# A change to a kernel

A Trainium2 kernel in Tile. Each change is traced through the code before it is run; then its result is given, and at the end why.

## The inputs

From the reference program:

~~~python
D_MODEL = 1024
BATCH = 1
SEQ = 512
DEPTH = 1
D_CONV = 1024
CONV_K = 31
D_RNN = 1280
LRU_HEADS = 16
LRU_BLOCK = D_RNN // LRU_HEADS
LRU_CONV_K = 4
LRU_C = 8.0
D_FF = ((int(math.ceil(8 * D_MODEL / 3)) + 255) // 256) * 256
IN_SPLITS = (2 * D_CONV, D_RNN, D_RNN, D_MODEL, D_MODEL)
D_IN = sum(IN_SPLITS)
EPS = 1e-6
kernel_name = "hybrid_conformer_conv_rglru_gated_block"
_drawn_inputs = setup_inputs
def setup_inputs(seed: int = 0) -> dict:
    key = jax.random.key(seed)
    ks = jax.random.split(key, 32)
    f32 = jnp.float32
    L = DEPTH
    def nrm(k, shape, fan_in, scale=1.0):
        return jax.random.normal(k, shape, f32) * (scale * fan_in ** -0.5)
    def small(k, shape, s=0.02):
        return jax.random.normal(k, shape, f32) * s
    x = jax.random.normal(ks[0], (BATCH, SEQ, D_MODEL), f32)
    a0 = jax.random.uniform(ks[16], (L, D_RNN), f32, 0.9, 0.999)
    lru_lambda = jnp.log(a0) - jnp.log1p(-a0)
    return {
        "x": x,
        "norm1_g": 1.0 + small(ks[1], (L, D_MODEL)),
        "w_in": nrm(ks[2], (L, D_MODEL, D_IN), D_MODEL),
        "b_in": small(ks[3], (L, D_IN)),
        "conv_dw_w": nrm(ks[4], (L, CONV_K, D_CONV), CONV_K),
        "conv_dw_b": small(ks[5], (L, D_CONV)),
        "conv_ln_g": 1.0 + small(ks[6], (L, D_CONV)),
        "conv_ln_b": small(ks[7], (L, D_CONV)),
        "conv_w_out": nrm(ks[8], (L, D_CONV, D_MODEL), D_CONV),
        "conv_b_out": small(ks[9], (L, D_MODEL)),
        "lru_conv_w": nrm(ks[10], (L, LRU_CONV_K, D_RNN), LRU_CONV_K),
        "lru_conv_b": small(ks[11], (L, D_RNN)),
        "lru_wa": nrm(ks[12], (L, LRU_HEADS, LRU_BLOCK, LRU_BLOCK), LRU_BLOCK),
        "lru_ba": small(ks[13], (L, D_RNN)),
        "lru_wx": nrm(ks[14], (L, LRU_HEADS, LRU_BLOCK, LRU_BLOCK), LRU_BLOCK),
        "lru_bx": small(ks[15], (L, D_RNN)),
        "lru_lambda": lru_lambda,
        "lru_w_out": nrm(ks[17], (L, D_RNN, D_MODEL), D_RNN),
        "w_mix_out": nrm(ks[18], (L, D_MODEL, D_MODEL), D_MODEL),
        "norm2_g": 1.0 + small(ks[19], (L, D_MODEL)),
        "ffn_w1": nrm(ks[20], (L, D_MODEL, D_FF), D_MODEL),
        "ffn_w3": nrm(ks[21], (L, D_MODEL, D_FF), D_MODEL),
        "ffn_w2": nrm(ks[22], (L, D_FF, D_MODEL), D_FF),
        "norm_f_g": 1.0 + small(ks[23], (D_MODEL,)),
    }
def setup_inputs(seed=0):
    import zlib
    import numpy as np
    out = dict(_drawn_inputs(seed))
    spreads = {}
    factors = {'norm1_g': 5.179,
     'b_in': 2.971,
     'conv_dw_b': 16.362,
     'conv_ln_g': 40.078,
     'conv_ln_b': 42.212,
     'conv_b_out': 30.379,
     'lru_conv_b': 11.073,
     'lru_ba': 41.321,
     'lru_bx': 35.742,
     'norm2_g': 16.303,
     'norm_f_g': 24.489}
    for name, (base, spread) in spreads.items():
        noise = np.random.default_rng([zlib.crc32(name.encode()), seed]).standard_normal(out[name].shape)
        drawn = base * np.exp(spread * noise) if base else spread * noise
        out[name] = __import__('jax').numpy.asarray(drawn.astype(out[name].dtype))
    for name, factor in factors.items():
        out[name] = (out[name] * factor).astype(out[name].dtype)
    return out
~~~

## The kernel

This version passes the check below. Parts that the changes do not touch are left out, as marked.

~~~python
from contextlib import ExitStack
import concourse.bass as bass
import concourse.tile as tile
from concourse import mybir
from concourse.masks import make_identity
from concourse._compat import with_exitstack
F32 = mybir.dt.float32
F32R = mybir.dt.float32r
AF = mybir.ActivationFunctionType
ALU = mybir.AluOpType
P = 128
T = 512
D = 1024
DC = 1024
DR = 1280
DF = 2816
KC = 31
KL = 4
EPS = 1e-6
LRU_C = 8.0
NH, HB = 16, 80
NT = T // P
ND = D // P
NR = DR // P
NF = DF // P
SLOTS, SHORT, GATES = 59, 5, 6
RAW = 4
HL = 5
AHEAD = 4
WARM = 14
FEW, MANY = 32, 112
LAG = 12
STARTED = ((0, 2, 4), (5, 7, 9, 10))
BEGUN = tuple(k for ks in STARTED for k in ks)
ADDED = tuple(k for k in BEGUN if k)
WIDE = tuple(range(1, 11))
APART = (("b21", 9), ("b21", 10))
SUMS_FROM, SUMS_AHEAD = 7, 3
GATES_AT = 6
SEED_AT = 4
LATE_FIRST, LATE_AHEAD = 4, 2
SUMS_AT, SUMS_STEP, SUMS_LAG, STORE_LAG = 4, 3, 2, 4
ROWS = [
    ("norm1_g", 8), ("lru_lambda", 10), ("b_in", 52), ("lru_ba", 10), ("lru_bx", 10),
    ("conv_dw_b", 8), ("conv_ln_g", 8), ("conv_ln_b", 8), ("conv_b_out", 8), ("lru_conv_b", 10),
    ("norm2_g", 8), ("lru_conv_w", 40), ("conv_dw_w", 248),
]
N_FIRST = 5
def gate_pieces():
    out = []
    for j in range(5):
        lo, hi = P * j, P * (j + 1)
        heads = range(lo // HB, (hi - 1) // HB + 1)
        main, runs, blocks, at = [], [], [], 0
        for h in heads:
            c0, c1 = max(lo, HB * h), min(hi, HB * (h + 1))
            main.append((c0 - lo, c1 - c0, c0 - lo, c1 - c0, h, c0 - HB * h, c0 - HB * h))
            for r0, r1 in ((HB * h, c0), (c1, HB * (h + 1))):
                if r1 > r0:
                    assert r0 // P == (r1 - 1) // P
                    runs.append((at, r1 - r0, r0 // P, r0 % P))
                    blocks.append((at, r1 - r0, c0 - lo, c1 - c0, h, r0 - HB * h, c0 - HB * h))
                    at += r1 - r0
        assert at == (112 if j % 2 else FEW)
        out.append((main, runs, blocks))
    return out
@with_exitstack
def tile_block(ctx, tc, a, out):
    nc = tc.nc
    pool = lambda name, bufs, **k: ctx.enter_context(tc.tile_pool(name=name, bufs=bufs, **k))
    consts = pool("consts", 1)
    raws = pool("raws", RAW)
    hls = pool("hls", HL)
    wsums = pool("wsums", 2)
    psum = pool("psum", 6, space=bass.MemoryType.PSUM)
    psum2 = pool("psum2", 2, space=bass.MemoryType.PSUM)
    def tiles(tag, bufs):
        p_ = pool(tag, bufs)
        return lambda name, dtype=F32: p_.tile([P, T], dtype, tag=tag, name=name)
    longt, shortt, gatet = tiles("long", SLOTS), tiles("short", SHORT), tiles("gate", GATES)
    def pairt(name, dtype=F32R):
        return longt(f"{name}h", dtype), longt(f"{name}l", dtype)
    def bank(name):
        return psum.tile([P, T], F32, tag="mm", name=name)
    def bank2(name):
        return psum2.tile([P, T], F32, tag="cv", name=name)
    vec, act, pe, pool_e = nc.vector, nc.scalar, nc.tensor, nc.gpsimd
    newest = {}
    def sub(eng, o, x, y):
        return eng.tensor_tensor(out=o, in0=x, in1=y, op=ALU.subtract)
    def split_to(h, l, full, eng, copy=act.copy):
        copy(h, full)
        if eng is vec and "tie" in newest:
            with tc.issue_after(newest["tie"]):
                last = sub(eng, l, full, h.bitcast(F32))
        else:
            last = sub(eng, l, full, h.bitcast(F32))
        if eng is pool_e:
            newest["sub"] = last.ins
        return h, l, last
    def split(name, full, eng, p_=None, copy=act.copy):
        p_ = p_ or pairt(name)
        return split_to(*p_, full, eng, copy)[:2]
    chunks = []
    held = {}
    emitted = [0]
    def wchunk(key, src, kt, cols, where="hl", lo=pool_e, after=None):
        chunks.append((key, src, kt, cols, where, lo, after))
    class Later:
        def tensor_tensor(self, **operands):
            self.operands = operands
    class InHalves:
        def tensor_tensor(self, out, in0, in1, op):
            for cs in (slice(0, T), slice(T, 2 * T)):
                last = pool_e.tensor_tensor(out=out[:, cs], in0=in0[:, cs], in1=in1[:, cs], op=op)
            return last
    def emit_chunk(copy=act.copy, lo_by=None):
        if emitted[0] == GATES_AT:
            load_gates()
        key, src, kt, cols, where, lo, after = chunks[emitted[0]]
# ... lines 121 to 125 left out
        else:
            raw = raws.tile([P, 1024], F32, tag="raw", name=f"raw_{key}")
# ... lines 128 to 140 left out
        elif where != "long":
            hl = hls.tile([P, 2, 1024], F32R, tag="hl", name=f"hl_{key}")
# ... lines 143 to 151 left out
    def emit_to(n, copy=act.copy, lo_by=None):
        while emitted[0] < min(len(chunks), n):
            emit_chunk(copy, lo_by)
    def weights(key, ahead=AHEAD):
        i = next(i for i, c in enumerate(chunks) if c[0] == key)
        emit_to(i + 1 + ahead)
        return held.pop(key)
    w_in = a["w_in"][0].rearrange("(k p) n -> p k n", p=P)
    def w_in_chunk(m):
        wchunk(f"in{m}", w_in[:, :, m * P : (m + 1) * P], ND, P)
    GLU, RX, RG, GA, GB = 0, 16, 26, 36, 44
    pieces = gate_pieces()
    dram = ctx.enter_context(tc.tile_pool(name="dram", bufs=1, space=bass.MemoryType.DRAM))
    both = dram.tile([DR, 2 * HB], F32, tag="both", name="both")
    gate_rows = both.rearrange("r (g n) -> r g n", g=2)
    def load_gates():
      with tc.issue_after(newest["load"]):
        for gi, name in enumerate(("lru_wa", "lru_wx")):
            nc.sync.dma_start(gate_rows[:, gi, :], a[name][0].rearrange("h r n -> (h r) n"))
# ... lines 171 to 173 left out
        def load(raw):
            pool_e.memset(raw[:, :512], 0.0)
            v = gate_view(raw[:, :512])
            for ei, blk in ((0, main), (1, blocks)):
                for r, nr, c, ncol, h, hr, hc in blk:
                    at_ = HB * (h + 8 * (j // 5)) + hr
                    nc.sync.dma_start(v[r : r + nr, :, ei, c : c + ncol], gate_rows[at_ : at_ + nr, :, hc : hc + ncol])
        def below(rv, h):
            if j % 5 % 2 == 0:
                x, y_ = (gate_view(v)[:, :, 1, :] for v in (rv, h))
                vec.tensor_copy(y_[FEW : 2 * FEW], x[:FEW])
                sub(pool_e, y_[2 * FEW : 3 * FEW], x[:FEW], y_[:FEW].bitcast(F32))
        wchunk(f"gate{j}", load, 1, 512, after=below)
    ORDER = """u0 u1 rx0 rx1 gb0 rx2 u2 g0 rx3 gb1 g1 u3 rx4 g2 gb2 r0 r1 u4 g3 rx5 rg0 g4 rx6 rg1 r2 r3 u5 g5 rx7
        gb3 rg2 rx8 g6 rg3 u6 r4 r5 g7 rx9 gb4 rg4 u7 g8 r6 r7 rg5 gb5 g9 rg6 gb6 r8 r9 rg7 gb7 ga0 rg8 ga1 rg9
        ga2 ga3 ga4 ga5 ga6 ga7""".split()
    ORDER = [(t.rstrip("0123456789"), int(t.lstrip("abcdefghijklmnopqrstuvwxyz"))) for t in ORDER]
# ... lines 191 to 200 left out
        for hf in range(2):
# ... lines 202 to 205 left out
    class Quartered:
        def __init__(self, name, w, kh, lo, parts=()):
# ... lines 208 to 210 left out
            self.sums = [dram.tile([P, len(kept) * T], F32, tag=f"{name}s_{k}", name=f"{name}s_{k}") for k in range(kh)]
            self.at = {}
            def quarter(n, k):
                if n[0] == "t":
                    return self.sums_at(n, k)
                i, h = int(n[1]) - 1, int(n[2]) - 1
                return w[:, k + kh * i, h * T : (h + 1) * T]
            def chunk(key, of):
                def load(raw_t):
                    for i, q in enumerate(of):
                        nc.sync.dma_start(raw_t[:, i * T : (i + 1) * T], quarter(*q))
                for i, q in enumerate(of):
                    self.at[q] = (f"{name}{key}", i)
                wchunk(f"{name}{key}", load, len(of), T, lo=lo)
# ... lines 225 to 231 left out
        def sums_at(self, n, k, c0=0, c1=T):
            at = T * [n_ for n_ in ("t2", "t1", "t4", "t3") if n_ not in self.parts].index(n)
            return self.sums[k][:, at + c0 : at + c1]
        def order(self):
            return [j for k in range(self.kh) for j in (k, k + self.kh)]
        def get(self, k, *names, ahead=AHEAD):
            out = []
            for n in names:
                if n in self.parts:
                    out.append(self.parts[n][k])
                    continue
                key, i = self.at[n, k]
                if key not in self.loaded:
                    self.loaded[key] = weights(key, ahead)
                h, l = self.loaded[key]
                out.append((h[:, i, :], l[:, i, :]))
            return out
        loaded = {}
        def make_sums(self, k):
            q = [raws.tile([P, 1024], F32, tag="raw", name=f"{self.name}ws{k}_{i}") for i in range(2)]
# ... lines 252 to 266 left out
    KF = NF // 2
    def f_quarter(n, k, w_, c0, c1):
        c, j = 4 * (int(n[1]) - 1), k + KF * (int(n[2]) - 1)
        return w_[:, c + c0 : c + c1, j * P : (j + 1) * P]
    f_raw = {}
    def f_load(n, k, raw=None):
        if raw is None:
            p_, tag = (wsums, "wsum") if n in ("b12", "b22") else (raws, "raw")
            raw = p_.tile([P, 1024], F32, tag=tag, name=f"raw_f{n}_{k}")
        for i, w_ in enumerate((w1, w3)):
            nc.sync.dma_start(raw[:, i * T : (i + 1) * T].rearrange("p (k n) -> p k n", k=4), f_quarter(n, k, w_, 0, 4))
        f_raw[n, k] = raw
    def f_sum(n, k):
        o, x = {"t1": ("b12", "b11"), "t2": ("b12", "b22"), "t3": ("b11", "t2"), "t4": ("b21", "t2")}[n]
        q, y = f_raw[o, k], f_raw[x, k]
        if n == "t3":
            sub(vec, q, y, q)
        elif n == "t4" and k in ADDED:
            pool_e.dma_start(out=q, in_=y, accum_op=ALU.add)
        else:
            vec.tensor_tensor(out=q, in0=q, in1=y, op=ALU.add)
        f_raw[n, k] = q
    def f_chunk(n, k):
        again = k in BEGUN
# ... lines 291 to 304 left out
        def after(rv, h):
            if n == "t1":
                f_sum("t2", k)
                f_sum("t3", k)
            if n == ("t1" if k in ADDED else "b22") and again:
                f_sum("t4", k)
            elif n == "b21" and not again:
                f_sum("t4", k)
# ... lines 313 to 317 left out
    F_PAIRS = list(range(KF))
    F_ORDER = []
    for k, before in zip(F_PAIRS, [None] + F_PAIRS):
# ... lines 321 to 327 left out
    def make_out_sums():
# ... lines 329 to 331 left out
        while todo or sums_due:
# ... lines 333 to 335 left out
            if todo and n >= SUMS_AT and (n - SUMS_AT) % SUMS_STEP == 0:
                k, c = todo.pop(0)
                raw = wsums.tile([P, 1024], F32, tag="wsum", name=f"ows{k}_{c}")
# ... lines 339 to 344 left out
                def sums(raw=raw, k=k, c=c):
                    q11, q12, q21, q22 = (raw[:, 256 * m : 256 * m + 256] for m in range(4))
                    with tc.issue_after(newest["sub"]):
                        sub(pool_e, q22, q22, q12)
                        sub(pool_e, q12, q12, q11)
                        pool_e.tensor_tensor(out=q11, in0=q22, in1=q11, op=ALU.add)
                        sub(pool_e, q21, q21, q11)
                def store(raw=raw, k=k, c=c):
                    with tc.issue_after(newest["load"]):
                        nc.sync.dma_start(
                            outq.sums[k][:, :].rearrange("p (m n) -> p m n", m=4)[:, :, c : c + 256],
                            raw.rearrange("p (m n) -> p m n", m=4),
                        )
# ... lines 358 to 361 left out
    x2_kept = [[dram.tile([P, T], F32, tag=f"x2k{t}{h}", name=f"x2k{t}{h}") for h in range(2)] for t in range(NT)]
    n_rows = sum(n for _, n in ROWS)
    n_first = sum(n for _, n in ROWS[:N_FIRST])
    par = consts.tile([P, n_rows], F32, name="par")
    starts = (0, ROWS[0][1], n_first)
    def row_at(c):
        b = sum(c >= s_ for s_ in starts) - 1
        return b + (c - starts[b]) // P, (c - starts[b]) % P
    at, col, parts = 0, {}, []
# ... lines 371 to 381 left out
    def load_rows(i):
        lo, m, src = parts[i]
        b, r = row_at(lo)
        nc.sync.dma_start(rowt[b][r : r + m, :P], src)
    x_nat = a["x"].rearrange("b (t p) d -> p (b t) d", p=P)
    x_rows = [wsums.tile([P, 2 * T], F32, tag="wsum", name=f"x{t}") for t in range(2)]
    xt = [[v[:, h * T : (h + 1) * T] for h in range(2)] for v in x_rows]
    xt += [[longt(f"x{t}{h}") for h in range(2)] for t in range(2, NT)]
    def load_x(t):
        if t < len(x_rows):
            nc.sync.dma_start(x_rows[t], x_nat[:, t, :])
            return
        for h in range(2):
            nc.sync.dma_start(xt[t][h], x_nat[:, t, h * T : (h + 1) * T])
    eps_t = consts.tile([P, 1], F32, name="eps_t")
    vec.memset(eps_t, EPS)
    warm = consts.tile([P, 1], F32, name="warm")
    act.activation(warm, eps_t, AF.Sqrt)
    ident = consts.tile([P, P], F32, name="ident")
    make_identity(nc, ident)
    ones = consts.tile([P, P], F32, name="ones")
    vec.memset(ones, 1.0)
    onesr = consts.tile([P, P], F32R, name="onesr")
    act.copy(onesr, ones)
    wp = bank2("warm")
    for _ in range(WARM):
# ... lines 408 to 411 left out
    load_rows(first[0])
    def rows_turned(c0, c1, now=True):
        pt = bank2(f"par_ps{c0}")
        for c in range(c0, c1, P):
            m = min(P, c1 - c)
            pe.transpose(pt[:, c - c0 : c - c0 + m], rowt[row_at(c)[0]][:m, :P], ident[:m, :m])
        if now:
            vec.tensor_copy(par[:, c0:c1], pt[:, : c1 - c0])
        return pt
    def pc(name, i):
        return par[:, col[name] + i : col[name] + i + 1]
    def mm3(ps, ws, xs, lo_behind=0):
        n = 3 * len(ws)
        i = 0
        three = [((wh, xh), (wh, xl), (wl, xh)) for (wh, wl), (xh, xl) in zip(ws, xs)]
        if lo_behind:
            his, los = [q[:2] for q in three], [q[2:] for q in three]
            three = [q for k in range(len(ws) + lo_behind) for q in his[k : k + 1] + los[max(0, k - lo_behind) : max(0, k - lo_behind + 1)]]
        for l, r in (q for qs in three for q in qs):
            pe.matmul(ps, l, r, start=i == 0, stop=i == n - 1)
            i += 1
    def w_tiles(key, kt, ahead=AHEAD):
        h, l = weights(key, ahead)
        return [(h[:, k, :], l[:, k, :]) for k in range(kt)]
    stats = consts.tile([P, 3 * NT, 3], F32, name="stats")
    n_stats = [0]
    def rstd_begin(half, junk):
        i = n_stats[0]
        n_stats[0] += 1
        ss, r = stats[:, i, :2], stats[:, i, 2:3]
        act.activation(junk, half, AF.Square, accum_out=ss[:, 0:1])
        vec.tensor_scalar(out=ss[:, 0:1], in0=ss[:, 0:1], scalar1=1.0 / D, scalar2=EPS, op0=ALU.mult, op1=ALU.add)
        return ss, r
    def rstd_end(begun, half, junk):
        ss, r = begun
        act.activation(junk, half, AF.Square, accum_out=ss[:, 1:2])
        act.activation(r, ss[:, 1:2], AF.Sqrt, scale=1.0 / D, bias=ss[:, 0:1])
        vec.reciprocal(r, r)
        return r
    held_banks = {}
    def turn(ps, rows, hf, t, c):
        src = rows[2 * hf + t][c // 4][:, (c % 4) * P : (c % 4 + 1) * P]
        pe.transpose(ps[:, t * P : (t + 1) * P], src, ident)
    def turn_half(name, rows, gname, dest, hf, bk, some=range(ND), full=None):
        cs = slice(hf * 256, hf * 256 + 256)
        for c in some:
            if c in held_banks:
                ps = held_banks.pop(c)
                turn(ps, rows, hf, 1, c)
            else:
                ps = bk[c % len(bk)](f"{name}{hf}{c}")
                for t in range(2):
                    turn(ps, rows, hf, t, c)
            g = pc(gname, c)
            h, l = (v[:, cs] for v in dest[c])
            if full:
                f = full[c][:, cs]
                newest["half"] = act.activation(f, ps[:, :256], AF.Copy, scale=g).ins
                _, _, last = split_to(h, l, f, vec)
                continue
            if c == 0 and hf == 1:
                vec.tensor_scalar(out=h, in0=ps[:, :256], scalar1=g, scalar2=None, op0=ALU.mult)
            else:
                act.activation(h, ps[:, :256], AF.Copy, scale=g)
            last = vec.scalar_tensor_tensor(out=l, in0=ps[:, :256], scalar=g, in1=h.bitcast(F32), op0=ALU.mult, op1=ALU.subtract)
        return last.ins
    def parts_of(pair_tiles, cs=slice(0, T)):
        return [(h[:, cs], l[:, cs]) for h, l in pair_tiles]
    h1p = [pairt(f"h1{c}") for c in range(ND)]
    def norm1_begin(t):
        junk = [shortt(f"n1j{t}{h}") for h in range(2)]
        return rstd_begin(xt[t][0], junk[0]), junk
    def norm1_sums(t):
        ss, r = stats[:, n_stats[0], :2], stats[:, n_stats[0], 2:3]
        n_stats[0] += 1
        junk = [shortt(f"n1j{t}{h}") for h in range(2)]
        act.activation(junk[0], xt[t][0], AF.Square, accum_out=ss[:, 0:1])
        vec.tensor_tensor_reduce(
            out=junk[1], in0=xt[t][1], in1=xt[t][1], scale=1.0 / D, scalar=EPS,
            op0=ALU.mult, op1=ALU.add, accum_out=ss[:, 1:2],
        )
        act.activation(r, ss[:, 0:1], AF.Sqrt, scale=1.0 / D, bias=ss[:, 1:2])
        return r
    def norm1_scaled(t, h, r, eng=vec):
        v = xt[t][h]
        if eng is vec:
            vec.tensor_scalar(out=v, in0=v, scalar1=r, scalar2=None, op0=ALU.mult)
        else:
            act.activation(v, v, AF.Copy, scale=r)
    def norm1_rows(t, between=None, shared=False, begun=None):
        st, junk = begun or norm1_begin(t)
        if between:
# ... lines 504 to 507 left out
        vec.tensor_scalar(out=xt[t][0], in0=xt[t][0], scalar1=r, scalar2=None, op0=ALU.mult)
# ... lines 509 to 515 left out
    HALVES = [slice(0, 256), slice(256, 512)]
    EARLY = 1
    LO_BEHIND = (2, ND)
    EARLY_IN = [(GLU + j + 8 * o) for j in range(EARLY) for o in range(2)]
    early = []
    def early_mm(i, hf):
        m = EARLY_IN[i]
        if hf == 0:
            early.append((m, w_tiles(f"in{m}", ND, 0), bank(f"z{m}")))
        _, ws, ps = early[i]
        mm3(ps[:, HALVES[hf]], ws, parts_of(h1p, HALVES[hf]), LO_BEHIND[i] if hf == 0 else 0)
    c4, c8 = (consts.tile([P, NR], F32, name=n) for n in ("c4", "c8"))
    bh = consts.tile([P, 2, NR], F32, name="bh")
    lru_t = consts.tile([P, 3, NR], F32, name="lru_t")
# ... lines 530 to 533 left out
        vec.tensor_scalar(out=e, in0=lam, scalar1=-1.0, scalar2=None, op0=ALU.mult)
        vec.tensor_tensor(out=ab, in0=lam, in1=e, op=ALU.max)
# ... lines 536 to 538 left out
        vec.tensor_scalar(out=q, in0=ab, scalar1=2.0, scalar2=None, op0=ALU.add)
        vec.reciprocal(q, q)
        vec.tensor_tensor(out=s, in0=q, in1=ab, op=ALU.mult)
        vec.tensor_tensor(out=q, in0=q, in1=s, op=ALU.mult)
        vec.tensor_tensor(out=s2, in0=q, in1=ab, op=ALU.mult)
        n_terms = 9
        vec.tensor_scalar(out=po, in0=s2, scalar1=1.0 / (2 * n_terms - 1), scalar2=None, op0=ALU.mult)
        for k in range(n_terms - 2, 0, -1):
            vec.scalar_tensor_tensor(out=po, in0=po, scalar=1.0 / (2 * k + 1), in1=s2, op0=ALU.add, op1=ALU.mult)
        vec.scalar_tensor_tensor(out=s, in0=po, scalar=1.0, in1=s, op0=ALU.add, op1=ALU.mult)
        vec.tensor_scalar(out=e, in0=e, scalar1=0.0, scalar2=0.5, op0=ALU.max, op1=ALU.mult)
        vec.tensor_tensor(out=cc, in0=e, in1=s, op=ALU.add)
        vec.tensor_scalar(out=c8, in0=cc, scalar1=-LRU_C, scalar2=None, op0=ALU.mult)
        vec.tensor_scalar(out=c4, in0=cc, scalar1=-LRU_C / 2, scalar2=None, op0=ALU.mult)
    ET = mybir.EngineType
    with tc.manual_schedule(engines={ET.PE, ET.Activation, ET.DVE, ET.SP}):
        def turned_first(channels):
            for c in channels:
                held_banks[c] = (bank2 if c == 3 else bank)(f"tx0{c}")
                turn(held_banks[c], xt, 0, 0, c)
# ... lines 559 to 586 left out
        _, ws, ps = early[0]
        for c, (w_, x_) in enumerate(zip(ws, parts_of(h1p, HALVES[1]))):
# ... lines 589 to 597 left out
    h1 = parts_of(h1p)
    def b_in(m):
        return pc("b_in", m)
    ready = {m: ps for m, _, ps in early}
    def in_mm(m):
        if m in ready:
            return ready.pop(m)
        ws = w_tiles(f"in{m}", ND)
        ps = bank(f"z{m}")
        mm3(ps, ws, h1)
        return ps
    u = []
    un = []
    def dw(c, s):
        return pc("conv_dw_w", (KC - 1 - s) * 8 + c)
    def beside():
        tot = None
        for c0 in range(0, 8, 2):
            while len(u) < c0 + 2:
                yield
            cs = (c0, c0 + 1)
            acc = {}
            for c in cs:
                acc[c] = bank2(f"cv{c}")
                act.activation(acc[c], u[c], AF.Identity, scale=dw(c, 0), bias=pc("conv_dw_b", c))
            for s in range(1, KC):
                for c in cs:
                    vec.scalar_tensor_tensor(out=acc[c][:, s:], in0=u[c][:, : T - s], scalar=dw(c, s), in1=acc[c][:, s:], op0=ALU.mult, op1=ALU.add)
                    yield
            for c in cs:
                act.copy(u[c], acc[c])
                yield
        uc = u
        def column_mean(name, tot, scale):
            ps = bank2(f"{name}p")
            for i, v in enumerate(tot):
                pe.matmul(ps, onesr, v, start=i == 0, stop=i == 1)
            act.activation(ps, ps, AF.Copy, scale=scale)
            return ps
        def pause(n):
            for _ in range(n):
                yield
        tot = longt("lnmt")
        vec.tensor_tensor(out=tot, in0=uc[0], in1=uc[1], op=ALU.add)
        for c in range(2, 8):
            yield
            vec.tensor_tensor(out=tot, in0=tot, in1=uc[c], op=ALU.add)
        tot = split("lnms", tot, vec)
        yield from pause(LAG)
        mean = column_mean("lnm", tot, 1.0 / DC)
        yield
        tot = longt("lnvt")
        for c in range(8):
            sub(vec, uc[c], uc[c], mean)
            q = tot if c == 0 else shortt(f"sq{c}")
            act.activation(q, uc[c], AF.Square)
            yield
            if c:
                vec.tensor_tensor(out=tot, in0=tot, in1=q, op=ALU.add)
                yield
        tot = split("lnvs", tot, vec)
        yield from pause(LAG)
        rs = column_mean("lnv", tot, 1.0 / DC)
        act.activation(rs, rs, AF.Sqrt, bias=eps_t)
        vec.reciprocal(rs, rs)
        yield from pause(5)
        for c in range(8):
            vec.tensor_tensor(out=uc[c], in0=uc[c], in1=rs, op=ALU.mult)
            yield
            act.activation(uc[c], uc[c], AF.Silu, scale=pc("conv_ln_g", c), bias=pc("conv_ln_b", c))
            un.append(split(f"un{c}", uc[c], vec))
            yield
    side = beside()
    def run_beside(n):
        for _ in range(n):
            next(side, None)
    def glu(j):
        pv = in_mm(GLU + j)
        run_beside(6 if j > 1 else 0)
        pg = in_mm(GLU + 8 + j)
        sg = shortt(f"sg{j}")
        act.activation(sg, pg, AF.Sigmoid, bias=b_in(GLU + 8 + j))
        uj = longt(f"u{j}")
        vec.scalar_tensor_tensor(out=uj, in0=pv, scalar=b_in(GLU + j), in1=sg, op0=ALU.add, op1=ALU.mult)
        u.append(uj)
        run_beside(6 if j else 0)
    xb, xbp = [], []
    def rx(j):
        ps = in_mm(RX + j)
        act.activation(ps, ps, AF.Identity, bias=b_in(RX + j))
        o = longt(f"xb{j}")
        lw = lambda s: pc("lru_conv_w", (KL - 1 - s) * NR + j)
        act.activation(o, ps, AF.Identity, scale=lw(0), bias=pc("lru_conv_b", j))
# ... lines 691 to 693 left out
        p_ = pairt(f"xb{j}")
# ... lines 695 to 715 left out
    hs = xb
    def gates(j):
# ... lines 718 to 720 left out
        for g in range(2):
# ... lines 722 to 730 left out
            for k, (l, r) in enumerate(mms):
                pe.matmul(ps, l, r, start=k == 0, stop=k == len(mms) - 1)
            banks.append(ps)
        r_, i_ = banks
        th = gatet(f"th{j}")
        act.activation(th, r_, AF.Tanh, scale=0.5, bias=bh[:, 0, j : j + 1])
        act.activation(i_, i_, AF.Tanh, scale=0.5, bias=bh[:, 1, j : j + 1])
        A = gatet(f"ea{j}")
        act.activation(A, th, AF.Exp, scale=c8[:, j : j + 1], bias=c8[:, j : j + 1])
        act.activation(r_, th, AF.Tanh, scale=c4[:, j : j + 1], bias=c4[:, j : j + 1])
        vec.scalar_tensor_tensor(out=r_, in0=A, scalar=1.0, in1=r_, op0=ALU.add, op1=ALU.mult)
        vec.scalar_tensor_tensor(out=xb[j], in0=i_, scalar=1.0, in1=xb[j], op0=ALU.add, op1=ALU.mult)
        vec.tensor_scalar(out=A, in0=r_, scalar1=1.0, scalar2=None, op0=ALU.add)
        vec.scalar_tensor_tensor(out=th, in0=A, scalar=1.0, in1=r_, op0=ALU.add, op1=ALU.mult)
        rec[j] = A, th
    rec = {}
    def recur(j):
        A, m2 = rec.pop(j)
        mu = bank(f"mu{j}")
        act.activation(mu, m2, AF.Sqrt, scale=-0.25)
        vec.tensor_tensor(out=mu, in0=xb[j], in1=mu, op=ALU.mult)
        vec.tensor_tensor_scan(xb[j], A, mu, 0.0, op0=ALU.mult, op1=ALU.add)
    sgb, sga = [None] * 8, [None] * 8
    def sig(base, j, dest, name):
        ps = in_mm(base + j)
        dest[j] = longt(f"{name}{j}")
        act.activation(dest[j], ps, AF.Sigmoid, bias=b_in(base + j))
    y = []
    def rg(j):
        ps = in_mm(RG + j)
        act.activation(ps, ps, AF.Gelu_apprx_tanh, bias=b_in(RG + j))
        vec.tensor_tensor(out=ps, in0=hs[j], in1=ps, op=ALU.mult)
        y.append(split(f"y{j}", ps, vec))
    sums_steps = make_out_sums()
    for kind, j in ORDER:
# ... lines 766 to 786 left out
        ps = bank(f"yb{j}")
        mm3(ps, ws, y)
        vec.tensor_tensor(out=sgb[j], in0=ps, in1=sgb[j], op=ALU.mult)
# ... lines 790 to 795 left out
    for _ in sums_steps:
        pass
    add = lambda o, x, y: vec.tensor_tensor(out=o, in0=x, in1=y, op=ALU.add)
    LO, HI = HALVES
    class Sevenfold:
        def __init__(self, q):
            self.q, self.uv, self.ops, self.rest = q, {}, {}, {}
            self.name, self.kh = q.name, q.kh
        def tile(self, j, make):
            k, i = j % self.kh, j // self.kh
            if i == 0:
                self.uv[k] = longt(f"{self.name}u{k}"), longt(f"{self.name}v{k}")
            for dst, cs in zip(self.uv[k], HALVES):
                make(cs, dst[:, HALVES[i]])
            if i and self.name != "o":
                self.pair(k)
# ... lines 812 to 824 left out
        def others(self, k):
            if k in self.rest:
                return
            ua, va = self.uv[k]
            e = (gatet if self.name == "o" and k < GATES else longt)(f"{self.name}e{k}")
            sub(vec, e[:, HI], ua[:, LO], va[:, LO])
            sub(vec, va[:, LO], va[:, HI], e[:, HI])
            sub(vec, e[:, LO], ua[:, HI], va[:, LO])
            self.rest[k] = e, va
        def product(self, banks, i, x_, w_, start, stop, again=False):
            (xh, xl), (wh, wl) = x_, w_
            ts = slice(i * P, (i + 1) * P)
            for n, (l_, r_) in enumerate(((xh, wh), (xh, wl), (xl, wh))):
                pe.matmul(banks[i], l_[:, ts], r_, start=start and n == 0, stop=stop and n == 2, skip_group_check=again)
        def run(self, sums, begun, end):
            n, kh, get = self.name, self.kh, self.q.get
            quarter = lambda p_, cs: tuple(v[:, cs] for v in p_)
            plus = lambda t, h, b_: add(sums[t][h], b_, sums[t][h])
            late = {}
            def split_late(ks):
                for k in ks:
                    if k < kh and k not in late:
                        self.others(k)
                        e, va = self.rest[k]
                        late[k] = split(f"{n}eb{k}", e, vec), split(f"{n}vb{k}", va, vec)
            r1, r2, r5 = ([bank(f"{n}{r}{i}") for i in range(2)] for r in ("r1", "r2", "r5"))
            for k in range(kh):
                for kk in range(min(kh, k + 1 + SUMS_AHEAD)):
                    self.pair(kk)
                wb21, wb11, wt1 = get(k, "b21", "b11", "t1")
                u_, sp = self.ops[k]
                todo = [(r1, quarter(u_, LO), wb11), (r2, quarter(u_, HI), wb21), (r5, (sp[:, LO], sp[:, HI]), wt1)]
                ends = k == kh - 1
                order = [(r, i) for i in range(2) for r in (0, 1)] + [(2, 0), (2, 1)] if ends else [(r, i) for r in range(3) for i in range(2)]
                for r, i in order:
                    self.product(todo[r][0], i, *todo[r][1:], k == 0, ends)
                    if ends and r == 1:
                        plus(i, 0, r1[i])
                        plus(i, 0, r2[i])
# ... lines 864 to 867 left out
            def second(k, wb22, wt2, wt3):
                split_late(range(k + 1 + LATE_AHEAD))
                e, va = late[k]
                todo = [(r7, quarter(e, HI), wt3), (r1, quarter(va, LO), wt2), (r2, quarter(e, LO), wb22)]
                ends = k == kh - 1
                order = [(r, i) for i in range(2) for r in (1, 2)] + [(0, 0), (0, 1)] if ends else [(r, i) for r in range(3) for i in range(2)]
                for r, i in order:
                    self.product(todo[r][0], i, *todo[r][1:], r != 1 and k == 0, ends, r == 1)
            def third(i, ks, cols=None):
                for dst, cs in cols or [(r1[i], slice(0, T))]:
                    for k in ks:
                        (wh, wl), = get(k, "t4")
                        self.product({i: dst}, i, quarter(late[k][1], HI), (wh[:, cs], wl[:, cs]), False, k == kh - 1, True)
# ... lines 881 to 890 left out
    for n, j in enumerate(mixq.order()):
        ws = w_tiles(f"co{j}", ND)
        ps = bank(f"ya{j}")
        mm3(ps, ws, un)
        o = sga[j]
        vec.scalar_tensor_tensor(out=o, in0=ps, scalar=pc("conv_b_out", j), in1=o, op0=ALU.add, op1=ALU.mult)
        m7.tile(j, lambda cs, dst: add(dst, o[:, cs], yb[j][:, cs]))
        if n == 0:
            mixq.make_sums(3)
    x2 = [[longt(f"x2{t}{h}") for h in range(2)] for t in range(NT)]
    for t in range(NT):
        for h in range(2):
            nc.sync.dma_start(x2[t][h], x_nat[:, t, h * T : (h + 1) * T])
    h2p = []
    for c in range(ND):
        if c < ND // 2:
            both_ = longt(f"h2{c}", F32R)
            h2p.append((both_[:, :256], both_[:, 256:]))
        else:
            h2p.append(pairt(f"h2{c}"))
    h2f = [longt(f"hf{c}") for c in range(ND)]
    xs, turned_banks = [], {}
    def turned_first(q):
        for c0 in (4 * q, 4 * q + 1):
            ps = bank(f"th0{c0}")
            for c, cs in zip((c0, c0 + 2), HALVES):
                turned_banks[c] = ps[:, cs]
                for t in range(2):
                    turn(turned_banks[c], xs, 0, t, c)
        for c in range(4 * q, 4 * q + 4):
            g, ps = pc("norm2_g", c), turned_banks[c]
            h, l = (v[:, LO] for v in h2p[c])
            act.activation(h, ps, AF.Copy, scale=g)
            vec.scalar_tensor_tensor(out=l, in0=ps, scalar=g, in1=h.bitcast(F32), op0=ALU.mult, op1=ALU.subtract)
    def full_first(*channels):
        for c in channels:
            act.activation(h2f[c][:, LO], turned_banks[c], AF.Copy, scale=pc("norm2_g", c))
    def mix_end(second, plus, r1, r2, r7, third):
        sc = [[longt(f"xs{t}{h}") for h in range(2)] for t in range(NT)]
        xs.extend(sc)
        begun = [rstd_begin(x2[t][0], sc[t][0]) for t in range(2)]
        def scaled(t, h):
            r = rstd_end(begun[t], x2[t][h], sc[t][h])
            for i in range(2):
                vec.tensor_scalar(out=sc[t][i], in0=x2[t][i], scalar1=r, scalar2=None, op0=ALU.mult)
                nc.sync.dma_start(x2_kept[t][i][:, :], x2[t][i])
# ... lines 937 to 967 left out
    f_held = {}
    def f_product(ps, k, x_, w_, again=False, ahead=AHEAD, matrices=range(2)):
        if 0 in matrices:
            f_held[w_, k] = weights(f"f{w_}_{k}", ahead)
        apart = (w_, k) in APART
        for i in matrices:
            h, l = f_held[w_, k][i] if apart else f_held[w_, k]
            for c, (xh, xl) in enumerate(x_):
                for m, (lw, rx_) in enumerate(((h, xh), (h, xl), (l, xh))):
                    pe.matmul(
                        ps[:, HALVES[i]], lw[:, 4 * i * (not apart) + c, :], rx_, start=not (again or i or c or m),
                        stop=bool(i and c == 3 and m == 2), skip_group_check=True,
                    )
    def f_wide(banks, k, x_, both_, w_, again=False):
        h, l = weights(f"f{w_}_{k}")
        for i, ps in enumerate(banks):
            for c, (xh, _) in enumerate(x_):
                pe.matmul(ps, h[:, 4 * i + c, :], both_[c], start=c == 0 and not again, stop=False, skip_group_check=True)
                pe.matmul(ps[:, LO], l[:, 4 * i + c, :], xh, start=False, stop=c == 3, skip_group_check=True)
    kept, opened = {}, {}
    a11, a12 = (parts_of(h2p[4 * i : 4 * i + 4], HALVES[0]) for i in range(2))
    def begin(k, ahead=AHEAD):
        opened[k] = bank(f"fr_{k}")
        f_product(opened[k], k, a11, "b11", ahead=ahead)
        kept[k] = longt(f"keep{k}")
        newest["kept"] = act.copy(kept[k], opened[k]).ins
        o7.uv[k] = [longt(f"ou{k}"), None]
    def go_on(k, ahead=AHEAD, matrices=range(2)):
        f_product(opened[k], k, a12, "b21", True, ahead, matrices)
    for k in STARTED[0]:
        begin(k, 0)
    go_on(STARTED[0][0], 0)
    emit_to(emitted[0] + 3)
    f_in = {n: [] for n in ("a22", "s1", "s2", "s3", "s4")}
    f_in["a11"], f_in["a12"] = a11, a12
    def turned_last(c):
        ps = (bank2 if c < ND // 2 else bank)(f"th1{c}")
        for t in range(2):
            turn(ps, xs, 1, t, c)
        f = h2f[c][:, HI]
        newest["half"] = act.activation(f, ps[:, :256], AF.Copy, scale=pc("norm2_g", c)).ins
        if c >= ND // 2:
            h, l = (v[:, HI] for v in h2p[c])
            split_to(h, l, f, vec)
    def f_inputs(k):
        a1, a2 = h2f[k], h2f[k + 4]
        g = [longt(f"hs{k}_{i}") for i in range(2)]
        s1, s2, s3, s4 = (v[:, cs] for v in g for cs in HALVES)
        sub(vec, s1, a2[:, HI], a1[:, HI])
        sub(vec, s3, a1[:, LO], a1[:, HI])
        for o, x, y in ((s2, s3, a2[:, HI]), (s4, a2[:, LO], s2)):
            newest["s"] = vec.scalar_tensor_tensor(out=o, in0=x, scalar=-1.0, in1=y, op0=ALU.mult, op1=ALU.subtract).ins
        s12, s34 = [split(f"hs{k}_{i}", v, vec) for i, v in enumerate(g)]
        for n, p_, cs in (
            ("a22", h2p[k + 4], HI), ("s1", s12, LO), ("s2", s12, HI), ("s3", s34, LO), ("s4", s34, HI),
        ):
            f_in[n].append(tuple(v[:, cs] for v in p_))
    with tc.manual_schedule(engines={ET.PE}):
        for q in range(4):
            for c in (q, q + 4):
                turned_last(c)
            go_on(STARTED[0][1 + q // 2], 0, [q % 2])
# ... lines 1030 to 1034 left out
    def f_out(c, dst, sign=1.0):
        s_ = shortt("sl")
        act.activation(s_[:, LO], c[:, LO], AF.Silu, scale=sign)
        vec.scalar_tensor_tensor(out=dst, in0=c[:, HI], scalar=sign, in1=s_[:, LO], op0=ALU.mult, op1=ALU.mult)
    def f_out_first(k):
        f_out(opened[k], o7.uv[k][0][:, LO])
    for k in STARTED[0]:
        with tc.issue_after(newest["half"]):
            f_out_first(k)
    with tc.manual_schedule(engines={ET.PE}):
        for n, k in enumerate(STARTED[1]):
            begin(k, 0)
            with tc.issue_after(newest["kept"]):
                if n < 2:
                    f_inputs(2 + n)
                with tc.issue_after(newest["s"]):
                    emit_to(emitted[0] + 1 + (n == len(STARTED[1]) - 1))
        for n, k in enumerate(STARTED[1]):
            go_on(k, AHEAD - (n > 1))
            if n:
                f_out_first(STARTED[1][n - 1])
    s1_both, s4_both = ([longt(f"{n}b{c}", F32R) for c in range(4)] for n in ("s1", "s4"))
    def side_by_side(both_, parts_):
        for cs, v in zip(HALVES, parts_):
            pool_e.dma_start(both_[:, cs].bitcast(F32), v.bitcast(F32))
    for both_, parts_ in zip(s1_both, f_in["s1"]):
        side_by_side(both_, parts_)
    seven = {}
    def one_tile(name, k, wide):
        o = shortt(f"{name}_{k}")
        for cs, ps in zip(HALVES, wide):
            act.copy(o[:, cs], ps[:, LO])
            add(o[:, cs], ps[:, HI], o[:, cs])
        return o
    def ffn_product(n, k):
        b_ = seven.setdefault(k, {})
        x_ = {"b11": "a11", "b21": "a12", "b22": "s4", "t1": "s1", "t2": "s2", "t3": "s3", "t4": "a22"}[n]
        r = {"b11": "a", "b21": "b", "b22": "a", "t1": "e", "t2": "a", "t3": "c", "t4": "c"}[n]
        if n == "b22" and k in WIDE:
            f_wide(b_["e"], k, f_in[x_], s4_both, n, True)
            sb = one_tile("sb", k, b_["e"])
            add(sb, b_["us"], sb)
            f_out(sb, o7.uv[k][0][:, HI], -1.0)
            return
        if n == "t1" and k:
            wide = b_["e"] = [bank2(f"fe{i}_{k}") for i in range(2)]
            f_wide(wide, k, f_in[x_], s1_both, n)
            b_["se"] = one_tile("se", k, wide)
            return
        if n in ("b11", "t1"):
            b_[r] = (bank2 if r == "e" else bank)(f"f{r}_{k}")
        if n == "t2" and k in BEGUN:
            b_[r] = bank(f"f{r}_{k}")
            with tc.issue_after(newest["kept"]):
                act.copy(b_[r], kept[k])
        ps = b_[r]
        f_product(ps, k, f_in[x_], n, n not in ("b11", "t1"))
        if n == "t2" and k in WIDE:
            b_["us"] = shortt(f"us_{k}")
            act.copy(b_["us"], ps)
            b_["c"] = ps
        elif n in ("b11", "t2"):
            new = b_["b" if n == "b11" else "c"] = bank(f"f{n}_{k}")
            act.copy(new, ps)
            if n == "b11":
                o7.uv[k] = [longt(f"ou{k}"), None]
        elif n == "t1":
            b_["se"] = shortt(f"se_{k}")
            act.copy(b_["se"], ps)
        elif n == "b22":
            add(ps, ps, b_["se"])
        elif n == "t3":
            newest["added"] = add(b_["se"], ps, b_["se"]).ins
        if n not in ("b11", "t1", "t2"):
            i, cs = {"b21": (0, LO), "b22": (0, HI), "t3": (1, HI), "t4": (1, LO)}[n]
            if o7.uv[k][i] is None:
                o7.uv[k][i] = longt(f"ov{k}")
            f_out(b_["se"] if n == "t3" else ps, o7.uv[k][i][:, cs], -1.0 if n in ("b22", "t3") else 1.0)
        if n == "t4" and k >= SUMS_FROM:
            o7.pair(k - SUMS_FROM)
    with tc.manual_schedule(engines={ET.PE}):
        for n, k in F_ORDER:
            ffn_product(n, k)
            if (n, k) == ("t1", 0):
                f_out_first(STARTED[1][-1])
                for both_, parts_ in zip(s4_both, f_in["s4"]):
                    side_by_side(both_, parts_)
    x2 = [[longt(f"x2b{t}{h}") for h in range(2)] for t in range(NT)]
    gf = pairt("gf", F32)
    o_nat = out.rearrange("b (t p) d -> p (b t) d", p=P)
    def loads():
        for t in range(NT):
            for h in range(2):
                nc.sync.dma_start(x2[t][h], x2_kept[t][h][:, :])
        for h in range(2):
            nc.sync.dma_start(gf[h], a["norm_f_g"][h * T : (h + 1) * T].partition_broadcast(P))
    def finish_begin(t):
        o = [longt(f"of{t}{i}") for i in range(2)]
        jk = [bank(f"jk{t}{i}") for i in range(2)]
        begun = rstd_begin(x2[t][1], jk[0])
        vec.tensor_tensor(out=o[1], in0=x2[t][1], in1=gf[1], op=ALU.mult)
        return o, jk[1], begun
    def finish(t, o, jk, begun, first):
        r = rstd_end(begun, first, jk)
        vec.scalar_tensor_tensor(out=o[0], in0=first, scalar=r, in1=gf[0], op0=ALU.mult, op1=ALU.mult)
        vec.tensor_scalar(out=o[1], in0=o[1], scalar1=r, scalar2=None, op0=ALU.mult)
        for i in (0, 1):
            nc.sync.dma_start(o_nat[:, t, i * T : (i + 1) * T], o[i])
# ... lines 1143 to 1159 left out
        for h_, cs in zip(halves, HALVES):
# ... lines 1161 to 1172 left out
        vec.scalar_tensor_tensor(out=ss[:, 0:1], in0=ss[:, 1:2], scalar=1.0 / D, in1=ss[:, 0:1], op0=ALU.mult, op1=ALU.add)
        vec.tensor_tensor(out=o[0][:, LO], in0=halves[0], in1=gf[0][:, LO], op=ALU.mult)
        rstd_end((ss, r), halves[1], jk[:, HI])
        act.activation(o[0][:, LO], o[0][:, LO], AF.Copy, scale=r)
        vec.scalar_tensor_tensor(out=o[0][:, HI], in0=halves[1], scalar=r, in1=gf[0][:, HI], op0=ALU.mult, op1=ALU.mult)
        nc.sync.dma_start(o_nat[:, 3, :T], o[0])
        act.activation(o[1][:, HI], o[1][:, HI], AF.Copy, scale=r)
        vec.tensor_scalar(out=o[1][:, LO], in0=o[1][:, LO], scalar1=r, scalar2=None, op0=ALU.mult)
        nc.sync.dma_start(o_nat[:, 3, T:], o[1])
    o7.run(x2, loads, out_end)
_INS = [
# ... lines 1184 to 1188 left out
_OUTS = [((1, T, D), "float32")]
def kernel(**inputs):
# ... lines 1191 to 1197 left out
    for name in _INS:
        arr = _np.ascontiguousarray(inputs[name])
        arrays[f"in_{name}_dram"] = arr
        args[name] = nc.dram_tensor(f"in_{name}_dram", arr.shape, _mybir.dt.from_np(arr.dtype), kind="ExternalInput").ap()
    outs = [
        nc.dram_tensor(f"out_{i}_dram", shape, _mybir.dt.from_np(_np.dtype(dtype)), kind="ExternalOutput").ap()
        for i, (shape, dtype) in enumerate(_OUTS)
# ... lines 1205 to 1210 left out
~~~

## The check

Each version is built for the chip and then run in the instruction-level simulator with its race detector on. The run must end, and the outputs must be finite and agree with the reference within bounds. A version can fail by a data race, a semaphore race, a deadlock, NaN or inf, wrong values, a read of memory that it has not written, or a refusal by the build. The simulator fills memory that was never written with NaN and refuses most reads of bytes that still belong to an earlier tile. Tile gives a tile its slot at its first write; tiles of one tag take their slots in the order in which the code first writes them, while other ready work may be reordered; a deadlock over slots is found when the kernel is built. The race detector takes semaphore waits and drains, with what follows from them, as order. Queue order serves between TensorE's matmuls and transposes, except in the row-tile case below; on another engine it does not order a compute instruction's write after an earlier compute instruction's read, whatever the distance. It also counts as data races, when nothing orders them, two engines on one PSUM bank and 32-partition quadrant, reads included; two matmuls from different row tiles of one tiling mode into one bank and quadrant; and two Pool instructions in which different Q7 cores both read or both write the same 16 partitions, the cores being counted from each operand's start partition. A wait on an engine's compute instruction covers its earlier compute instructions. Most reads of SBUF or PSUM bytes last written under another tensor's name are refused, padding included.

## Change 1, to the kernel above

~~~diff
--- before.py
+++ after.py
@@ -23,7 +23,7 @@
 ND = D // P
 NR = DR // P
 NF = DF // P
-SLOTS, SHORT, GATES = 59, 5, 6
+SLOTS, TWINS, SHORT, GATES = 37, 8, 5, 6
 RAW = 4
 HL = 5
 AHEAD = 4
@@ -33,7 +33,7 @@
 STARTED = ((0, 2, 4), (5, 7, 9, 10))
 BEGUN = tuple(k for ks in STARTED for k in ks)
 ADDED = tuple(k for k in BEGUN if k)
-WIDE = tuple(range(1, 11))
+WIDE = tuple(range(11))
 APART = (("b21", 9), ("b21", 10))
 SUMS_FROM, SUMS_AHEAD = 7, 3
 GATES_AT = 6
@@ -78,6 +78,10 @@
         p_ = pool(tag, bufs)
         return lambda name, dtype=F32: p_.tile([P, T], dtype, tag=tag, name=name)
     longt, shortt, gatet = tiles("long", SLOTS), tiles("short", SHORT), tiles("gate", GATES)
+    twins = pool("twin", TWINS)
+    def twint(name, dtype=F32R):
+        v = twins.tile([P, 2, T], dtype, tag="twin", name=name)
+        return v[:, 0, :], v[:, 1, :], v
     def pairt(name, dtype=F32R):
         return longt(f"{name}h", dtype), longt(f"{name}l", dtype)
     def bank(name):
@@ -477,7 +481,7 @@
         return last.ins
     def parts_of(pair_tiles, cs=slice(0, T)):
         return [(h[:, cs], l[:, cs]) for h, l in pair_tiles]
-    h1p = [pairt(f"h1{c}") for c in range(ND)]
+    h1p = [twint(f"h1{c}")[:2] for c in range(ND)]
     def norm1_begin(t):
         junk = [shortt(f"n1j{t}{h}") for h in range(2)]
         return rstd_begin(xt[t][0], junk[0]), junk
@@ -665,7 +669,7 @@
             vec.tensor_tensor(out=uc[c], in0=uc[c], in1=rs, op=ALU.mult)
             yield
             act.activation(uc[c], uc[c], AF.Silu, scale=pc("conv_ln_g", c), bias=pc("conv_ln_b", c))
-            un.append(split(f"un{c}", uc[c], vec))
+            un.append(split(f"un{c}", uc[c], vec, twint(f"un{c}")[:2]))
             yield
     side = beside()
     def run_beside(n):
@@ -846,7 +850,8 @@
                     if k < kh and k not in late:
                         self.others(k)
                         e, va = self.rest[k]
-                        late[k] = split(f"{n}eb{k}", e, vec), split(f"{n}vb{k}", va, vec)
+                        p_ = twint if n == "mx" else pairt
+                        late[k] = split(None, e, vec, p_(f"{n}eb{k}")[:2]), split(None, va, vec, p_(f"{n}vb{k}")[:2])
             r1, r2, r5 = ([bank(f"{n}{r}{i}") for i in range(2)] for r in ("r1", "r2", "r5"))
             for k in range(kh):
                 for kk in range(min(kh, k + 1 + SUMS_AHEAD)):
@@ -908,7 +913,7 @@
             h2p.append((both_[:, :256], both_[:, 256:]))
         else:
             h2p.append(pairt(f"h2{c}"))
-    h2f = [longt(f"hf{c}") for c in range(ND)]
+    h2f = [(gatet if c < GATES else longt)(f"hf{c}") for c in range(ND)]
     xs, turned_banks = [], {}
     def turned_first(q):
         for c0 in (4 * q, 4 * q + 1):
@@ -982,7 +987,7 @@
         h, l = weights(f"f{w_}_{k}")
         for i, ps in enumerate(banks):
             for c, (xh, _) in enumerate(x_):
-                pe.matmul(ps, h[:, 4 * i + c, :], both_[c], start=c == 0 and not again, stop=False, skip_group_check=True)
+                pe.matmul(ps.rearrange("p (m n) -> p m n", m=2), h[:, 4 * i + c, :], both_[c], start=c == 0 and not again, stop=False, skip_group_check=True)
                 pe.matmul(ps[:, LO], l[:, 4 * i + c, :], xh, start=False, stop=c == 3, skip_group_check=True)
     kept, opened = {}, {}
     a11, a12 = (parts_of(h2p[4 * i : 4 * i + 4], HALVES[0]) for i in range(2))
@@ -998,6 +1003,7 @@
         begin(k, 0)
     go_on(STARTED[0][0], 0)
     emit_to(emitted[0] + 3)
+    f_both = {"t1": [], "b22": []}
     f_in = {n: [] for n in ("a22", "s1", "s2", "s3", "s4")}
     f_in["a11"], f_in["a12"] = a11, a12
     def turned_last(c):
@@ -1017,7 +1023,10 @@
         sub(vec, s3, a1[:, LO], a1[:, HI])
         for o, x, y in ((s2, s3, a2[:, HI]), (s4, a2[:, LO], s2)):
             newest["s"] = vec.scalar_tensor_tensor(out=o, in0=x, scalar=-1.0, in1=y, op0=ALU.mult, op1=ALU.subtract).ins
-        s12, s34 = [split(f"hs{k}_{i}", v, vec) for i, v in enumerate(g)]
+        both_ = [twint(f"hs{k}_{i}") for i in range(2)]
+        s12, s34 = [split(None, v, vec, p_[:2]) for v, p_ in zip(g, both_)]
+        f_both["t1"].append(both_[0][2][:, :, LO])
+        f_both["b22"].append(both_[1][2][:, :, HI])
         for n, p_, cs in (
             ("a22", h2p[k + 4], HI), ("s1", s12, LO), ("s2", s12, HI), ("s3", s34, LO), ("s4", s34, HI),
         ):
@@ -1053,12 +1062,6 @@
             go_on(k, AHEAD - (n > 1))
             if n:
                 f_out_first(STARTED[1][n - 1])
-    s1_both, s4_both = ([longt(f"{n}b{c}", F32R) for c in range(4)] for n in ("s1", "s4"))
-    def side_by_side(both_, parts_):
-        for cs, v in zip(HALVES, parts_):
-            pool_e.dma_start(both_[:, cs].bitcast(F32), v.bitcast(F32))
-    for both_, parts_ in zip(s1_both, f_in["s1"]):
-        side_by_side(both_, parts_)
     seven = {}
     def one_tile(name, k, wide):
         o = shortt(f"{name}_{k}")
@@ -1071,14 +1074,14 @@
         x_ = {"b11": "a11", "b21": "a12", "b22": "s4", "t1": "s1", "t2": "s2", "t3": "s3", "t4": "a22"}[n]
         r = {"b11": "a", "b21": "b", "b22": "a", "t1": "e", "t2": "a", "t3": "c", "t4": "c"}[n]
         if n == "b22" and k in WIDE:
-            f_wide(b_["e"], k, f_in[x_], s4_both, n, True)
+            f_wide(b_["e"], k, f_in[x_], f_both[n], n, True)
             sb = one_tile("sb", k, b_["e"])
             add(sb, b_["us"], sb)
             f_out(sb, o7.uv[k][0][:, HI], -1.0)
             return
-        if n == "t1" and k:
+        if n == "t1" and k in WIDE:
             wide = b_["e"] = [bank2(f"fe{i}_{k}") for i in range(2)]
-            f_wide(wide, k, f_in[x_], s1_both, n)
+            f_wide(wide, k, f_in[x_], f_both[n], n)
             b_["se"] = one_tile("se", k, wide)
             return
         if n in ("b11", "t1"):
@@ -1117,8 +1120,6 @@
             ffn_product(n, k)
             if (n, k) == ("t1", 0):
                 f_out_first(STARTED[1][-1])
-                for both_, parts_ in zip(s4_both, f_in["s4"]):
-                    side_by_side(both_, parts_)
     x2 = [[longt(f"x2b{t}{h}") for h in range(2)] for t in range(NT)]
     gf = pairt("gf", F32)
     o_nat = out.rearrange("b (t p) d -> p (b t) d", p=P)
~~~

### Trace

1. The hunks in order.
 - Constants: `SLOTS` 59 to 37 (long tiles of 2 KiB), `TWINS` 8 (4 KiB each), `WIDE` now includes k=0.
 - `twint`: tag "twin", [P, 2, T], returns two halves and the whole.
 - `h1p`: 16 long tiles become 8 twins.
 - `un`: 16 long tiles become 8 twins.
 - `late` for "mx": twins in place of pairs.
 - `h2f[0..5]`: from long to gate.
 - `f_wide`: output bank viewed as [P, 2, 256].
 - `f_both`: views of the `hs` twins replace `s1_both`, `s4_both` and their Pool DMAs.
 - `ffn_product`: k=0 takes the wide path for t1 and b22.

2. Space. Long falls from 118 to 74 KiB, twins add 32 KiB: 106 KiB against 118. No refusal for lack of space arises here.

3. Is the new wide operand right? `twint` gives `v[:, 0, :]` to h and `v[:, 1, :]` to l, and `split(None, v, vec, p_[:2])` writes both. `both_[0][2][:, :, LO]` is therefore s1's h in columns 0..255 and s1's l in 256..511 of the streamed order. `both_[1][2][:, :, HI]` is s4's h and l, because `s1, s2, s3, s4` are LO, HI, LO, HI of the two tiles. The removed DMA placed the same two halves side by side. The moving pattern is 2 runs of 256 in one partition, with dim 0 the partitions; the output is the same 512 fp32 of one bank, viewed as [P, 2, 256], so no bank is crossed. The values and the operands agree.

4. Does the removal of the Pool DMAs lose an order? The matmuls now read the twins directly, under the twin's own name, after the act copy and the vector subtraction that write it. Tile tracks those accesses. Both halves are fully written by `split_to`. This closes.

5. k=0 on the wide path. t1 opens `fe0_0` and `fe1_0` with start on the first matmul over the whole 512 columns, so the later `l` matmul on LO accumulates. t2 (0 is in `BEGUN`) copies `kept[0]` into a bank, continues, then sets `us` and `b_["c"]`. b22 accumulates into the same `e` banks and ends in `one_tile`. t3 adds to `se`. The names `se`, `us`, `c` and `e` are all set before use. `f_out_first(STARTED[1][-1])` still follows t1 of k=0. This closes on the printed lines; the inside of `f_chunk` is left out.

6. `h2f` in the gate pool: six tiles c=0..5 exactly fill six slots. Earlier gate tiles `th`, `ea` end with `recur`. `others` for "o" takes gate tiles only later, after `f_inputs` has read `h2f`. This closes.

7. Twin turnover. Eight slots go to h1 (8), then un (8), then mx late (4 k times 2 = 8), then hs (4 times 2 = 8). Each set must wait for the one before. mx late waits for `un`, last read by the `co` products, which do not need mx late. hs waits for mx late, last read in the mx `third`, before FFN work. These two handovers close. The first one needs a closer look: `in_mm` passes the whole `h1` to `mm3` for each m, so all eight h1 twins live until the matmuls of ga7, the last entry of `ORDER`. Until then no `un` twin can be written, and no `u[c]` can be released, since `split(f"un{c}", uc[c], vec, ...)` is its last reader.

8. Can the work up to ga7 finish with 37 long slots while all eight `u` stay? The end of `ORDER` reads `rg7 gb7 ga0 rg8 ga1 rg9 ga2 ... ga7`. Long tiles live when y9 is to be written:
 - u: 8, held by step 7;
 - sgb: 8, kept past the yb products, which multiply them in place, until the `co` loop;
 - y0..y8: 9 pairs, 18, kept because `mm3(ps, ws, y)` needs all ten;
 - sga0, sga1: 2, kept until the `co` loop.
 That is 36. xb9 is already free after `vec.tensor_tensor(out=ps, in0=hs[j], in1=ps, ...)`. y9h takes slot 37. y9l needs a 38th.

9. Could other work release one? The sgb and y tiles wait for yb, which needs y9. The sga tiles wait for `co`, which needs `un`. The u tiles wait for `un`, which needs an h1 twin, which needs ga7's matmuls. So it depends on whether ga7 can run first. `in_mm` takes `bank(...)`, six banks of tag "mm". rg9's bank stays held, since the subtraction for y9l reads `ps`. ga2, ga3, ga4, ga5 and ga6 take the other five. Each waits for its Sigmoid into a new long tile, first written behind y9l in the tag's order. ga7 would need a seventh bank. The circle is closed: y9l, slot, u, un, twin h1, ga7, bank, rg9 and ga2, y9l.

10. Cross-check against the passing code. There h1 used 16 long slots, so the same point needed 38 + 16 = 54 of 59, and sga2..sga6 made it 59 exactly; ga7 then ran and freed h1. The same count in the new scheme is 38 of 37, one short. The `ORDER` loop's body is left out; the count uses the printed `sig`, `rg`, `beside` and `in_mm`, and assumes that the body calls them in the printed order and that the yb loop follows it. Any long tile used by a chunk with `where` "long" would only raise the count.

11. Later phases, briefly. In the FFN the 16 hs tiles and 8 `both` tiles leave long, so the demand falls by 24 against a cut of 22, and two `h2f` tiles remain in long. The tail of `run` is partly left out and cannot be counted fully.

12. Weighing. The wide operands, k=0 and the gate reuse close. What remains is the slot circle of steps 8 and 9, independent of timing because tiles of a tag are first written in code order and the resources on the circle are fixed. It would be met when the kernel is built. The margin is a single slot and part of the loop is unseen, so some doubt stays. The forecast is a deadlock over slots.

Verdict before the run: it deadlocks (chance of passing: 40 in 100).

### Result

The version deadlocked.

~~~text
DeadlockException: Deadlock detected!
Tile y9l_2803 (needed by I-2805, InstTensorTensor from kernel.py::94) is waiting for a slot of tag 'long' of pool 'long' (bufs=37); all of that tag's slots are held by sga0_2670, sga1_2756, sgb0_683, sgb1_940, sgb2_1177, sgb3_1755, sgb4_2155, sgb5_2414, sgb6_2531, sgb7_2628, u0_457, u1_533, u2_818, u3_1055, u4_1278, u5_1629, u6_2020, u7_2282, y0h_1403, y0l_1404, y1h_1535, y1l_1536, y2h_1799, y2l_1800, y3h_1939, y3l_1940, y4h_2198, y4l_2199, y5h_2371, y5l_2372, y6h_2488, y6l_2489, y7h_2587, y7l_2588, y8h_2715, y8l_2716, y9h_2802.
Tile z43_3046 (needed by I-3047, InstMatmult from kernel.py::435) is waiting for a slot of tag 'mm' of pool 'psum' (bufs=6); all of that tag's slots are held by z35_2775, z38_2820, z39_2862, z40_2907, z41_2942, z42_2994.
Tile hl_lo2_0_3079 (needed by I-3080, InstTensorCopy from kernel.py::96) is waiting for a slot of tag 'hl' of pool 'hls' (bufs=5); all of that tag's slots are held by hl_in43_2859, hl_lo0_0_2904, hl_lo0_1_2939, hl_lo1_0_2991, hl_lo1_1_3043.
Tile raw_lo4_0_3187 (needed by I-3188, InstDMACopy from kernel.py::138) is waiting for a slot of tag 'raw' of pool 'raws' (bufs=4); all of that tag's slots are held by raw_lo2_0_3077, raw_lo2_1_3082, raw_lo3_0_3128, raw_lo3_1_3133.
If the tiles on a line above must be live at the same time, raise bufs= for their tag or give some of them another tag.
  line 1207, in kernel: with _tile.TileContext(nc) as tc:
~~~

## Trying a fix

Steps 8 and 9 found this circle. The message's 37 holders of tag 'long' are their 8 `u`, 8 `sgb`, `sga0`, `sga1` and 19 `y` halves; `y9l` waits, while z43 (ga7) waits behind z35 (rg9) and z38 to z42. `SLOTS` must supply those 38, and five more for `sga2` to `sga6`.

~~~diff
--- before.py
+++ after.py
@@ -24,5 +24,5 @@
 NR = DR // P
 NF = DF // P
-SLOTS, TWINS, SHORT, GATES = 37, 8, 5, 6
+SLOTS, TWINS, SHORT, GATES = 43, 8, 5, 6
 RAW = 4
 HL = 5
~~~

With 43 slots `y9l` is the 38th and `sga2` to `sga6` take the rest, so rg9's bank returns, ga7 runs and frees the h1 twins for `un`. Long takes 86 KiB and twins 32, together the 118 KiB of the passing version. The FFN needs fewer long tiles than before. The risk is the output projection, whose `late` pairs still sit in long with 43 slots instead of 59, and whose lines are partly left out; a pass is likelier. Chance of passing: 77 in 100.

The patched version deadlocked.

~~~text
DeadlockException: Deadlock detected!
Tile sga6_3019 (needed by I-3020, InstActivation from kernel.py::761) is waiting for a slot of tag 'long' of pool 'long' (bufs=43); all of that tag's slots are held by lnvt_2973, sga0_2670, sga1_2756, sga2_2845, sga3_2887, sga4_2932, sga5_2967, sgb0_683, sgb1_940, sgb2_1177, sgb3_1755, sgb4_2155, sgb5_2414, sgb6_2531, sgb7_2628, u0_457, u1_533, u2_818, u3_1055, u4_1278, u5_1629, u6_2020, u7_2282, y0h_1403, y0l_1404, y1h_1535, y1l_1536, y2h_1799, y2l_1800, y3h_1939, y3l_1940, y4h_2198, y4l_2199, y5h_2371, y5l_2372, y6h_2488, y6l_2489, y7h_2587, y7l_2588, y8h_2715, y8l_2716, y9h_2802, y9l_2803.
Tile raw_fb22_0_4732 (needed by I-4733, InstDMACopy from kernel.py::281) is waiting for a slot of tag 'wsum' of pool 'wsums' (bufs=2); all of that tag's slots are held by ows10_256_3317, raw_fb12_0_4729.
[cut]
~~~

### A second try, on top of the first

The first circle is gone: `y9h`, `y9l` and `sga2` to `sga5` now have slots. The patch fell short, because its 43 left out the variance tiles of `beside`. The visible lines (the message is cut) name 8 `u`, 8 `sgb`, 20 `y`, `sga0` to `sga5` and `lnvt`, 43 in all; `sga6` waits. Behind it in the tag come `sga7` and, likely, the two halves of `lnvs`. But `lnvt` goes only after the split into `lnvs`, and each `u` only after `un`, which needs that variance. In the passing version h1's 16 long slots, freed by ga7, served here; change 1's `h1p` line turned them into twins. `lnvt` and `lnvs` need room outside long. The gate tag has six slots whose last users, `th9` and `ea9`, end with `recur(9)`, before rg9 and thus before `lnvt`. More long slots would exceed the old space total.

~~~diff
--- before.py
+++ after.py
@@ -651,5 +651,5 @@
         mean = column_mean("lnm", tot, 1.0 / DC)
         yield
-        tot = longt("lnvt")
+        tot = gatet("lnvt")
         for c in range(8):
             sub(vec, uc[c], uc[c], mean)
@@ -660,5 +660,5 @@
                 vec.tensor_tensor(out=tot, in0=tot, in1=q, op=ALU.add)
                 yield
-        tot = split("lnvs", tot, vec)
+        tot = split("lnvs", tot, vec, (gatet("lnvsh", F32R), gatet("lnvsl", F32R)))
         yield from pause(LAG)
         rs = column_mean("lnv", tot, 1.0 / DC)
~~~

Three of six gate slots carry the variance, so long holds 36 tiles of u, sgb and y plus `sga0` to `sga6`, 43. `sga7` waits with its value in z43, but ga7's matmuls have run by then, so the h1 twins free, `un0` is written and `u0` releases a slot. The gate tiles are free again before `h2f`. The risk left is a later count, above all in the partly unprinted output projection; a pass is likelier than not. Chance of passing: 73 in 100.

The patched version passed the check.

The run confirms that gate slots for `lnvt` and `lnvs` with 43 long slots end the stop; the patched version was not run on a chip. The patch cures the fault, and gives back six of the 22 slots cut. The first try's "five more for `sga2` to `sga6`" was too few: it left out `lnvt` and `lnvs`. That the gate tiles are free before `lnvt` rests partly on the left-out loop body. No run tested either hunk of the second patch alone.

## Why change 1 failed

A tag needs slots for every tile that is live or still to be written, in first-write order, before the next release that can come without a further slot of that tag. In the circle counted here that release is a `u`. Each `u` waits for its `un`, and the `un` waits for h1's last reader and for the variance. So the sga tiles written before it and `lnvt` with its split count along with the sgb and y tiles. In the second stop all ten y pairs had their slots and were still held. What kept the yb products, which read them last, from finishing is not in the printed lines or in the uncut part of the message. That no y tile could go first there is inferred.

Before change 1, h1 itself lay in long. Once ga7's matmuls had read it, its 16 slots could serve the later sga tiles, `lnvs` and `un`. Moved to twins, the freed h1 slots serve `un` but no long tile, so room taken from long no longer returned to it at this point.

On a chip. The build stops while the instructions are being ordered, so no program exists and nothing reaches a chip.

The trace in hindsight. The forecast was right. Steps 7 to 9 decided it: the live tiles, `y9l` short of a slot, and the banks of rg9 and ga2 to ga6.

Step 10 has the right conclusion but left out the variance. The first try's run shows `lnvt` in long ahead of `sga6`, so in the passing version the 59th slot would, in that order, go to `lnvt` and not to `sga6`. ga7's matmuls need a bank rather than a long slot, so h1 can still be read out there. "One short" names the first stop and not the whole need: six more slots in long still deadlocked.

The order inside the `ORDER` loop was assumed from left-out lines; the result settles that doubt for this point. Step 11's tail of `run` stayed uncounted, but the patched version passes it with 43 slots.

To carry over. When a change moves tiles to another tag and cuts the old tag's slots, count the live tiles at the tightest point in first-write order, short-lived ones included, and check whether each holder's last reader needs a slot or PSUM bank that is itself waiting. Slots that the moved tiles used to give back no longer return to the old tag.
